# A change to a kernel

A Trainium2 kernel in raw Bass. Each change is traced through the code before it is run; then its result is given, and at the end why.

## The inputs

From the reference program:

~~~python
D_MODEL = 1024
BATCH = 1
SEQ = 256
DEPTH = 1
GRID_W = 64
CTX_LEN = 256
NH_M = 4
DQK_M = D_MODEL // 8
DV_M = D_MODEL // 4
MLSTM_CHUNK = 128
NH_D = 8
DH_D = D_MODEL // 16
Q_BLOCK = 128
ROPE_BASE = 10000.0
N_EXPERTS = 32
TOP_K = 4
D_FF = D_MODEL
SWIGLU_LIMIT = 7.0
SWIGLU_ALPHA = 1.702
EXPERT_BLOCK = 128
NORM_EPS = 1e-6
SPLIT_SIZES = (NH_M * DQK_M, NH_M * DQK_M, NH_M * DV_M, 4 * NH_M, NH_M * DV_M,
               NH_D * 2 * DH_D, NH_D * 2 * DH_D, NH_D * 2 * DH_D, D_MODEL, D_MODEL)
IN_COLS = sum(SPLIT_SIZES)
DEPTH_2 = 2
N_META = 16
BLOCK = 128
PAD = BLOCK - N_META
D_RNN = D_MODEL
LRU_BLOCKS = 8
LRU_BS = D_RNN // LRU_BLOCKS
LRU_C = 8.0
CONV_A = 4
N_Q_HEADS = 16
N_KV_HEADS = 2
HEAD_DIM = 64
Q_PER_KV = N_Q_HEADS // N_KV_HEADS
WINDOW = 128
Q_DIM = N_Q_HEADS * HEAD_DIM
KV_DIM = N_KV_HEADS * HEAD_DIM
EVEN_IN = 2 * D_RNN + Q_DIM + 2 * KV_DIM
EVEN_MIX = D_RNN + Q_DIM
D_SSM = 2 * D_MODEL
SSD_HEADDIM = 64
SSD_HEADS = D_SSM // SSD_HEADDIM
def setup_inputs(seed=0):
    out = dict(first_inputs(seed))
    for name, value in second_inputs(seed + 1).items():
        if name != "x":
            out[name + "_2"] = value
    return out
def setup_inputs(seed=0):
    import zlib
    import numpy as np
    out = dict(_drawn_inputs(seed))
    spreads = {}
    factors = {'mlstm_norm_g': 15.088,
     'diff_norm_g': 9.536,
     'router_b': 3.156,
     'exp_b1': 8.0,
     'exp_b2': 37.553,
     'l0_lru_b_a_2': 40.372,
     'l0_lru_b_x_2': 8.0,
     'l0_ffn_conv_b_2': 5.439,
     'l1_ssm_conv_b_2': 7.747,
     'l1_ffn_conv_b_2': 8.0,
     'norm2_g': 2.673}
    for name, (base, spread) in spreads.items():
        noise = np.random.default_rng([zlib.crc32(name.encode()), seed]).standard_normal(out[name].shape)
        drawn = base * np.exp(spread * noise) if base else spread * noise
        out[name] = jnp.asarray(drawn.astype(out[name].dtype))
    for name, factor in factors.items():
        out[name] = (out[name] * factor).astype(out[name].dtype)
    return out
~~~

## The kernel

This version passes the check below. Parts that the changes do not touch are left out, as marked.

~~~python
import math
from contextlib import ExitStack
import concourse.bass as bass
from concourse import mybir
import numpy as np
F32 = mybir.dt.float32
I32 = mybir.dt.int32
U32 = mybir.dt.uint32
ALU = mybir.AluOpType
ACT = mybir.ActivationFunctionType
AX_X = mybir.AxisListType.X
P = 128
D = 1024
KT = D // P
T = 256
TT = T // P
EPS = 1e-6
NH_M, DV_M = 4, 256
NH_D, DH_D = 8, 64
LAM_INIT = 0.8 - 0.6 * math.exp(-0.3 * 0)
GRID_W, ROPE_BASE = 64, 10000.0
NE, TOPK, FF = 32, 4, 1024
LIMIT, ALPHA = 7.0, 1.702
GROUP = 32
CAPACITY = [3, 1, 2, 1, 3, 1, 2, 1, 4, 1, 2, 1, 1, 5, 1, 1, 2, 1, 4, 1, 2, 1, 3, 1, 2, 1, 2, 1, 1, 2, 1, 1]
GROUPS = sum(CAPACITY)
CHUNK, QUAD = 8, 4
CHUNKS, QUADS = GROUPS // CHUNK, GROUPS // QUAD
assert len(CAPACITY) == NE and GROUPS % CHUNK == 0
MORE = -(-(T - GROUP * min(CAPACITY)) // (2 * GROUP))
RANKS = [0] + [0] * (NE - 1)
for _rank, _at in enumerate(sorted(range(1, NE), key=lambda j: (-CAPACITY[j], j))):
    RANKS[_at] = _rank + 1
def parts(at, n):
    if at == 0 and n <= 3:
        return [n]
# ... lines 37 to 43 stand in the diff
    _g = 0
    for _size in parts(_at, _n):
        _first = STARTS[_at] + _g
        ITEMS.append((_at, list(range(_first, _first + _size)), _g == 0, _g + _size == _n))
        _g += _size
NI = len(ITEMS)
ITEM_OF = {g: n for n, (_, gs, _, _) in enumerate(ITEMS) for g in gs}
EXPERT_OF = {g: e for e, gs, _, _ in ITEMS for g in gs}
def runs(first, n):
    out, g = [], first
    while g < first + n:
        e = EXPERT_OF[g]
        end = min(first + n, STARTS[e] + CAPACITY[e])
        out.append((e, g - STARTS[e], g - first, end - g))
        g = end
    return out
def quad_due(n):
    done = [q for q in range(QUADS) if ITEM_OF[q * QUAD + QUAD - 1] == n - 2]
    return done[0] if done else None
def chunk_due(n):
    found = [c for c in range(1, CHUNKS) if ITEM_OF[c * CHUNK] == n + 1]
    return found[0] if found else None
TRIPLE = len(ITEMS[0][1]) > 2
def hidden_bank(g):
    return 3 if TRIPLE and g == 2 else 4 + g % 2
def turned_at(n):
    return (1, 5, 7) if n == 1 else (1, 3)
LEAD = CAPACITY[0] * GROUP
LEAD_PARTS = ((0, 2), (2, 5), (5, 8))
NLEAD = len(LEAD_PARTS)
assert 3 * LEAD <= 512
def lead_part(k):
    return next(i for i, (ka, kb) in enumerate(LEAD_PARTS) if ka <= k < kb)
ROW_BANKS = (2, 3, 6, 7)
META = 16
L = META + T
HEADS2, HD = 16, 64
SLOPES = [2.0 ** (-8.0 * (i + 1) / HEADS2) for i in range(HEADS2)]
FF2 = 2816
FT = FF2 // P
DS = 2 * D
ST = DS // P
SH, SG = 32, 8
CT = 32
LRU_C = 8.0
TOK = [(0, 128), (128, 128), (256, 16)]
SEG = [144, 0, 416]
STRIP = 432
R = 6
UW = 2048
NL = 2
def layout(items):
    at, out = 0, {}
    for name, n in items:
        out[name] = (at, n)
        at += n
    return out, at
PARAM, NPARAM = layout([
    ("c", 2 * KT), ("ada_b", 48), ("norm1_g", 8), ("norm2_g", 8), ("final_g", 8), ("mnorm_g", 8),
    ("dnorm_g", 8), ("lam_p", 4), ("gate_b", 16), ("router_b", NE),
    ("l0_pre", 8), ("l0_post", 8), ("lru_cw", 32), ("lru_cb", 8), ("lru_ba", 8), ("lru_bx", 8),
    ("lru_lam", 8), ("sinks", HEADS2 + 2), ("f0_pre", 8), ("f0_post", 8), ("f0_cw", 3 * 44), ("f0_cb", 44),
    ("l1_pre", 8), ("l1_post", 8), ("ssm_cw", 4 * CT), ("ssm_cb", CT), ("dt_bias", 1), ("a_log", 1),
    ("d_skip", ST), ("gnorm", ST), ("f1_pre", 8), ("f1_post", 8), ("f1_cw", 3 * 44), ("f1_cb", 44)])
CONST, NCONST = layout([
    ("ident", P), ("ones", P), ("eps", 1), ("eps2", 1), ("before", P), ("perm", P), ("mask", 2 * 512), ("cos", T), ("sin", T),
    ("slot", GROUP * max(CAPACITY)), ("iota", 2 * NE), ("tie", NE), ("tie_col", 1), ("half", 1), ("expert", 1),
    ("ranks", 2 * NE), ("caps", NE), ("slope", HEADS2 + 2), ("pen", 3 * P + L), ("causal", STRIP), ("gsel", 31 + P)])
FIRST = 2 * P + 2
PEN_OFF = -1.0e30
def constants():
    out = np.zeros((P, NCONST), np.float32)
    def put(name, value):
        at, n = CONST[name]
        out[:, at:at + n] = np.asarray(value, np.float32).reshape(-1, n)
    p, j = np.arange(P)[:, None], np.arange(P)[None, :]
    put("ident", p == j)
    put("ones", np.ones((P, P)))
    put("before", p < j)
    perm = np.zeros((P, P), np.float32)
# ... lines 124 to 139 left out
    put("slot", np.arange(GROUP * max(CAPACITY))[None, :] + 0.0)
# ... lines 141 to 148 left out
    put("caps", GROUP * np.array(CAPACITY)[None, :] + 0.0)
# ... lines 150 to 176 left out
        at, n = PARAM[name]
# ... lines 178 to 229 left out
    cut = np.cumsum([0, 512, 512, 1024, 16, 1024, 1024, 1024, 1024, 1024, 1024])
# ... lines 231 to 280 left out
        self.eng, self.sem, self.n = eng, sem, 0
# ... lines 282 to 287 left out
        self.eng, self.sem, self.i, self.per, self.n = eng, sem, i, per, 0
# ... lines 289 to 297 left out
def program(nc, dram, out):
    with ExitStack() as ctx:
# ... lines 300 to 302 left out
        def sem(name):
            if name not in sems:
                sems[name] = ctx.enter_context(nc.semaphore(name))
            return sems[name]
# ... lines 307 to 356 left out
        for n in range(NI + 1):
            if n < NI:
                e, groups, first, last = ITEMS[n]
# ... lines 360 to 365 left out
            if n > 0:
                e, groups, first, last = ITEMS[n - 1]
# ... lines 368 to 416 left out
        def project(pe, at, n_units, rhs, n, first=None, behind=None, a=0):
# ... lines 418 to 569 left out
        def project_tokens(pe, at, n_units, lhs, tiles, behind=None):
# ... lines 571 to 587 left out
        def norm_sums(pe, at, sq, n, tiles=KT):
# ... lines 589 to 593 left out
        def norm_root(act, at, dst, n, width, a=0):
# ... lines 595 to 675 left out
        xe = take(2, KT, CHUNK * GROUP, at=0)
# ... lines 677 to 687 left out
        sel = take(2, TT, CHUNK * GROUP, at=7680)
# ... lines 689 to 695 left out
        Place.at = 30720
# ... lines 697 to 713 left out
        slots = take(GROUP * max(CAPACITY))
# ... lines 715 to 720 left out
        Place.at = 0
# ... lines 722 to 743 left out
        Place.at = second
# ... lines 745 to 752 left out
        Place.at = second
# ... lines 754 to 802 left out
        def _(sp):
# ... lines 804 to 815 left out
            for n, (at, j) in enumerate(order):
# ... lines 817 to 823 left out
                elif s < len(spare):
                    sp.wait_ge(sem("phase"), 4 * 4)
                elif s == ES - 1:
# ... lines 827 to 834 left out
            with sp.If(most > 0):
                sp.wait_ge(sem("w2_item"), NI)
# ... lines 837 to 860 left out
        def _(act):
# ... lines 862 to 978 left out
            gate_copy(12)
            act.wait_ge(sem("head_sums"), 2)
            act.activation(rs8[:, :, :], bank[:, 0:4, :].rearrange("p a (b c) -> p (a b) c", c=T), ACT.Sqrt,
                           bias=cst("eps"), scale=1.0 / (2 * DH_D)).then_inc(sem("head_root"), 1)
            for n in range(13, 16):
                gate_copy(n)
            phase(act, 4)
            act.wait_ge(sem("bank_read0"), at.out // NL)
            act.wait_ge(sem("bank_read1"), at.out // NL)
            for n in range(8):
                act.activation(u[:, n, T:2 * T], u[:, n, T:2 * T], ACT.Sigmoid).then_inc(sem("gate_sig"), 1)
                act.activation(gb[:, n, :], gb[:, n, :], ACT.Sigmoid).then_inc(sem("gate_sig"), 1)
            for n in range(16):
                tile_skip(at, n % 2 == 1)
            def sqrt_table():
                act.activation(lamc[:, 6:7], cst("eps"), ACT.Sqrt)
            act.activation(fin_w[:, :], fin_w2[:, :], ACT.Sqrt)
            act.wait_ge(sem("merged"), 1)
            for k in range(KT):
                tile_taken(act, at, k % 2 == 1)
                act.activation(sq2[:, k, :], xT[:, k, :], ACT.Square)
                act.activation(u2T[:, k, :], xT[:, k, :], ACT.Copy, scale=A2[:, k:k + 1]).then_inc(sem("squares"), 1)
            at.norm += 1
            act.wait_ge(sem("norm_sum"), at.norm)
            act.activation(rsc[:, :], bank[:, NB_NORM, 0:TT], ACT.Sqrt, bias=cst("eps"), scale=1.0 / D)\
               .then_inc(sem("norm_root"), 1)
            act.activation(lamc[:, 7:8], cst("eps"), ACT.Exp)
            act.wait_ge(sem("u2_turned"), 1)
            for t in range(TT):
                for b in range(2):
                    act.activation(u2tok[:, t, b * 512:(b + 1) * 512], bank[:, turn_bank(t, b), :], ACT.Copy)\
                       .then_inc(sem("u2tok_ready"), 1)
            for t in range(TT):
                act.wait_ge(sem("top_negated"), t + 1)
                act.activation(pg[:, t, 0:NE], lg[:, t, :], ACT.Exp, bias=ntop[:, t:t + 1])\
                   .then_inc(sem("gate_exps"), 1)
            for i, (ka, kb) in enumerate(LEAD_PARTS):
                act.wait_ge(sem("gathered"), i + 1)
                for k in range(ka, kb):
                    ins = act.activation(xe[:, 0, k, 0:LEAD], bank[:, i, (k - ka) * LEAD:(k - ka + 1) * LEAD], ACT.Identity,
                                         bias=mod[:, 24 + k, 0:1])
                ins.then_inc(sem("xe_ready"), 1)
            act.wait_ge(sem("route_step"), 6)
            act.activation(pgT[0:2 * NE, :], bank[0:2 * NE, 6, 0:T], ACT.Copy).then_inc(sem("pgT_ready"), 1)
            def gathered(c, b, at_bank):
                act.wait_ge(sem("gathered"), NLEAD + 4 * c + b + 1)
                if c >= 2:
                    act.wait_ge(sem("w1_group"), CHUNK * (c - 1))
                lead = LEAD if c == 0 else 0
                for k in (2 * b, 2 * b + 1):
                    ins = act.activation(xe[:, c % 2, k, lead:], bank[:, at_bank, (k % 2) * 256 + lead:(k % 2 + 1) * 256],
                                         ACT.Identity, bias=mod[:, 24 + k, 0:1])
                ins.then_inc(sem("xe_ready"), 1)
            def gates_turned(q):
                act.wait_ge(sem("sg_turned"), q + 1)
                if q >= 2:
                    act.wait_ge(sem("quad_added"), q - 1)
                act.activation(sgT[:, q % 2, :], bank[:, 6 if q == QUADS - 1 else 7, 0:T], ACT.Copy)\
                   .then_inc(sem("sgT_ready"), 1)
            def results(n):
                act.wait_ge(sem("w2_item"), n + 1)
                for i, g in enumerate(ITEMS[n][1]):
                    if g // QUAD >= 2:
                        act.wait_ge(sem("quad_added"), g // QUAD - 1)
                    elif g // QUAD == 1:
                        act.wait_ge(sem("ys_cleared"), 2)
                    j = g % QUAD
                    b, col = (7, i * 256) if i < 2 else (3, 0)
                    for q in range(4):
                        ins = act.activation(ys[j * GROUP:(j + 1) * GROUP, (g // QUAD) % 2, q * 256:(q + 1) * 256],
                                             bank[q * GROUP:(q + 1) * GROUP, b, col:col + 256], ACT.Copy)
                    ins.then_inc(sem("ys_ready"), 1)
            def sigmoid(g):
                act.wait_ge(sem("h_biased"), g + 1)
                if g >= 2:
                    act.wait_ge(sem("act_ready"), g - 1)
                act.activation(sgm[:, g % 2, :], hg[:, g % 2, :], ACT.Sigmoid, scale=ALPHA).then_inc(sem("sig_ready"), 1)
            def hidden(g):
                act.wait_ge(sem("w1_group"), g + 1)
                if g >= 2:
# ... lines 1059 to 1066 stand in the diff
                if n == 1:
                    act.wait_ge(sem("bias_step"), 1)
                    act.activation(b1P[:, :, :], bank[:, 7, :].rearrange("p (a b) -> p a b", a=2 * KT), ACT.Copy)\
                       .then_inc(sem("pgT_ready"), 1)
                if n == 2:
                    act.wait_ge(sem("route_known"), 2)
                    most = act.value_load(most_i[0:1, 0:1], min_val=0, max_val=T)
                if 2 <= n:
                    results(n - 2)
                if before:
                    sigmoid(before[0])
                if quad is not None and quad < QUADS - 1:
                    gates_turned(quad)
                for g in before[1:]:
                    sigmoid(g)
                if chunk is not None:
                    for b in range(3):
                        gathered(chunk, b, 7)
# ... lines 1085 to 1090 stand in the diff
                    gates_turned(QUADS - 1)
            sqrt_table()
            with act.If(most > 0):
                more_barrier(act, 1)
                with act.Fori(0, MORE) as b:
                    with act.Fori(0, NE) as r:
                        i = b * NE + r
                        act.activation(actwarm[:, 0:1], ones[:, 0:1], ACT.Sigmoid)
                        act.wait_ge(sem("gathered"), i + (NLEAD + 4 * CHUNKS + 1))
                        for k in range(KT):
                            ins = act.activation(xe[:, 0, k, 0:2 * GROUP], bank[:, 7, k * 2 * GROUP:(k + 1) * 2 * GROUP],
                                                 ACT.Identity, bias=mod[:, 24 + k, 0:1])
                        ins.then_inc(sem("xe_ready"), 1)
                        act.wait_ge(sem("sg_turned"), i + (QUADS + 1))
                        act.activation(sgT[0:2 * GROUP, 0, :], bank[0:2 * GROUP, 6, 0:T], ACT.Copy).then_inc(sem("sgT_ready"), 1)
                        act.wait_ge(sem("more_used"), i * EU + (R + KT))
                        for g in range(2):
                            act.activation(ht[:, g, :], bank[:, 4 + g, :], ACT.Copy).then_inc(sem("ht_ready"), 1)
                        for g in range(2):
                            act.wait_ge(sem("h_biased"), i * 2 + (GROUPS + g + 1))
                            act.activation(sgm[:, g, :], hg[:, g, :], ACT.Sigmoid, scale=ALPHA).then_inc(sem("sig_ready"), 1)
                        act.wait_ge(sem("more_used"), i * EU + (R + EU))
                        for g in range(2):
                            for q in range(4):
                                ins = act.activation(ys[g * GROUP:(g + 1) * GROUP, 0, q * 256:(q + 1) * 256],
                                                     bank[q * GROUP:(q + 1) * GROUP, 4, g * 256:(g + 1) * 256], ACT.Copy)
                        ins.then_inc(sem("ys_ready"), 1)
                sqrt_table()
                more_barrier(act, 2)
            with act.Else():
                act.nop()
            at.unit = TAIL0
            at.h = 0
            def first_tiles():
                for k in range(KT):
                    act.wait_ge(sem("x2_ready"), k + 1)
                    act.activation(ym[:, k, META:], xT[:, k, :], ACT.Copy, scale=fin_g[:, k:k + 1]).then_inc(sem("ug_ready"), 1)
                    act.activation(sqb[:, k, META:], xT[:, k, :], ACT.Square, scale=fin_w[:, k:k + 1]).then_inc(sem("squares"), 1)
                at.h += KT
                at.norm += 1
                act.wait_ge(sem("norm_sum"), at.norm)
                act.activation(rsb[:, 0:META], bank[:, NB_NORM, 0:META], ACT.Sqrt, bias=cst("eps"), scale=1.0 / D)
                act.activation(rsb[:, META:], bank[:, NB_NORM, META:L], ACT.Sqrt, bias=cst("eps2"), scale=1.0 / D)\
                   .then_inc(sem("norm_root"), 1)
                at.norm += 1
                act.wait_ge(sem("norm_sum"), at.norm)
                act.activation(rs2, bank[:, 4, 0:T], ACT.Sqrt, bias=cst("eps"), scale=1.0 / D).then_inc(sem("norm_root"), 1)
            def pre_tiles(g, a=0):
                for k in range(KT):
                    act.wait_ge(sem("h_ready"), at.h + k + 1)
                    act.activation(ym[:, k, a:], hT[:, k, a:], ACT.Copy, scale=prm(g, k)).then_inc(sem("ug_ready"), 1)
                    act.activation(sqb[:, k, a:], hT[:, k, a:], ACT.Square).then_inc(sem("squares"), 1)
                at.h += KT
                norm_root(act, at, rsb[:, a:], L, D, a)
            def result_tiles(parts, g, a=0):
                sqrt_table()
                def single(k):
                    at.unit += parts - 1
                    o, free = tile_out(act, at, True)
                    act.activation(sqb[:, k, a:], o[:, a:L], ACT.Square).then_inc(sem("squares"), 1)
                    act.activation(ym[:, k, a:], o[:, a:L], ACT.Copy, scale=prm(g, k)).then_inc(free, 1)
                def first_product(k):
                    h = (L - a) // 2
                    place = deep_bank(at.seven, h)
                    n, at.deep, at.seven = at.deep, at.deep + 1, at.seven + 1
                    at.unit += 2 * parts
                    act.wait_ge(sem("deep_done"), deep_done(n, "m2"))
                    act.activation(ym[:, k, a:].rearrange("p (l t) -> p l t", l=2),
                                   place("m1").unsqueeze(1).to_broadcast([P, 2, h]), ACT.Copy).then_inc(sem("seven_first"), 1)
                def combined(k):
                    act.wait_ge(sem("seven_read"), at.seven)
                    for k in (k, k + 1):
                        act.activation(sqb[:, k, a:], ym[:, k, a:], ACT.Square).then_inc(sem("squares"), 1)
                        act.activation(ym[:, k, a:], ym[:, k, a:], ACT.Copy, scale=prm(g, k))
                single(0)
                for k in range(1, KT - 1, 2):
                    first_product(k)
                    combined(k)
                single(KT - 1)
                norm_root(act, at, rsb[:, a:], L, D, a)
# ... lines 1171 to 1346 left out
        def _(dve):
# ... lines 1348 to 1604 left out
            ins.then_inc(sem("sel_ready"), 1)
# ... lines 1606 to 1632 left out
            def select(c):
                if c >= 2:
                    dve.wait_ge(sem("gathered"), NLEAD + 4 * (c - 1))
                if c == 1:
                    dve.wait_ge(sem("w2_item"), 1)
                for e, g, at, n in runs(c * CHUNK, CHUNK):
# ... lines 1639 to 1643 left out
                ins.then_inc(sem("sel_ready"), 1)
# ... lines 1645 to 1665 left out
            def activate(g, n, i):
                e = ITEMS[n][0]
# ... lines 1668 to 1686 left out
            for n in range(NI + 2):
                before = ITEMS[n - 1][1] if 1 <= n <= NI else []
# ... lines 1689 to 1702 left out
                if n == NI:
                    select_gates(QUADS - 1)
            with dve.If(most > 0):
# ... lines 1706 to 1712 left out
                with dve.Fori(0, MORE) as b:
                    dve.tensor_scalar(gp[:, :, NE:2 * NE], gp[:, :, NE:2 * NE], -2.0 * GROUP, None, ALU.add).then_inc(sem("more_pass"), 1)
                    with dve.Fori(0, NE) as r:
# ... lines 1716 to 1721 left out
                        ins.then_inc(sem("sel_ready"), 1)
# ... lines 1723 to 1744 left out
            dve.wait_ge(sem("w2_item"), NI)
# ... lines 1746 to 1875 left out
            def ffn(n, a=0, a2=0):
# ... lines 1877 to 1884 left out
                for j in range(FT):
                    for c in range(2):
                        if j == 0:
                            dve.wait_ge(sem(f"bank_read{(at0 + c) % NL}"), (at0 + c) // NL + 1)
                        elif j not in SEVENS:
                            o, free = tile_out(dve, at, c == 1)
                            dve.wait_ge(free, (at.out + 1) // NL)
                        elif c == 0:
# ... lines 1893 to 2123 left out
        def _(pe):
# ... lines 2125 to 2390 left out
            def lead_gather(i):
# ... lines 2392 to 2396 left out
                mm.then_inc(sem("gathered"), 1)
# ... lines 2398 to 2424 left out
            def gather(c, b, at_bank):
                if c > 0:
                    pe.wait_ge(sem("xe_ready"), NLEAD + 4 * c + b)
                elif b > 1:
                    pe.wait_ge(sem("xe_ready"), NLEAD + b - 1)
                lead = LEAD if c == 0 else 0
                for k in (2 * b, 2 * b + 1):
                    for t in range(TT):
                        mm = pe.matmul(bank[:, at_bank, (k % 2) * 256 + lead:(k % 2 + 1) * 256], u2tok[:, t, k * P:(k + 1) * P],
                                       sel[:, c % 2, t, lead:], start=(t == 0), stop=(t == TT - 1))
                mm.then_inc(sem("gathered"), 1)
# ... lines 2436 to 2440 left out
            def scatter(q):
                pe.wait_ge(sem("ys_ready"), (q + 1) * QUAD)
                pe.wait_ge(sem("sgT_ready"), q + 1)
                for o in range(KT):
                    mm = pe.matmul(bank[:, o // 2, (o % 2) * T:(o % 2 + 1) * T], ys[:, q % 2, o * P:(o + 1) * P],
                                   sgT[:, q % 2, :], start=False, stop=True, skip_group_check=True)
                    if q == QUADS - 1 and o % 2 == 1:
                        mm.then_inc(sem("scattered"), 1)
                if q < QUADS - 1:
                    mm.then_inc(sem("quad_added"), 1)
            def turn_hidden(g):
                pe.wait_ge(sem("ht_ready"), g + 1)
                if g >= 1:
                    pe.wait_ge(sem("h_biased"), g)
                for c in range(4):
                    mm = pe.transpose(bank[:, 6, c * P:(c + 1) * P], ht[:, g % 2, c * P:(c + 1) * P], ident)
                mm.then_inc(sem("h_turned"), 1)
            def unit(e, j, first):
                s = slot_of[e, j]
                if first:
                    pe.wait_ge(sem(f"expert_filled{s}"), 16 * fill_of[e, j])
                return slot(s)
            def w1_step(n, k):
                e, groups, first, last = ITEMS[n]
                w = unit(e, k, first)
                for g in groups:
                    if k == 0 and g >= 2 and hidden_bank(g) > 3:
                        pe.wait_ge(sem("ht_ready"), g - 1)
                    if e == 0:
                        pe.wait_ge(sem("xe_ready"), lead_part(k) + 1)
                    elif k % 2 == 0:
                        pe.wait_ge(sem("xe_ready"), NLEAD + 4 * (g // CHUNK) + k // 2 + 1)
                    s = g % CHUNK * GROUP
                    for q in range(4):
                        mm = pe.matmul(bank[q * GROUP:(q + 1) * GROUP, hidden_bank(g), :], xe[:, (g // CHUNK) % 2, k, s:s + GROUP],
                                       w[:, q * 512:(q + 1) * 512], start=(k == 0), stop=(k == KT - 1))
                    if k == KT - 1:
                        mm.then_inc(sem("w1_group"), 1)
                if last and k < KT - 1:
                    mm.then_inc(sem("expert_used"), 1)
            def w2(n):
                e, groups, first, last = ITEMS[n]
                pe.wait_ge(sem("act_ready"), groups[-1] + 1)
                for j in range(4):
                    if n == NI - 1 and j == 1:
                        turn_gates(QUADS - 1)
                    w = unit(e, KT + j, first)
                    for c in range(2):
                        k = 2 * j + c
                        for i, g in enumerate(groups):
                            b, col = (7, i * 256) if i < 2 else (3, 0)
                            hidden = actT[:, n % 2, k, i * GROUP:(i + 1) * GROUP] if i < 2 else third[:, k, :]
                            for q in range(4):
                                mm = pe.matmul(bank[q * GROUP:(q + 1) * GROUP, b, col:col + 256], hidden,
                                               w[:, c * D + q * 256:c * D + (q + 1) * 256],
                                               start=(k == 0 and i != 1), stop=(k == KT - 1), skip_group_check=True)
                    if last and j < 3:
                        mm.then_inc(sem("expert_used"), 1)
                mm.then_inc(sem("w2_item"), 1)
            pe.wait_ge(sem("u2tok_ready"), 2 * TT)
            pe.wait_ge(sem("sel_ready"), 1)
            lead_gather(0)
            order_row()
            lead_gather(1)
            for n in range(NI + 2):
                before = ITEMS[n - 1][1] if 1 <= n <= NI else []
                quad, chunk = quad_due(n), chunk_due(n)
                if n == 1:
                    pe.wait_ge(sem("bias_loaded"), 32)
                    pe.wait_ge(sem("xe_ready"), NLEAD + 4)
                if n == 2:
                    pe.wait_ge(sem("bias_loaded"), 32)
                    pe.wait_ge(sem("route_known"), 2)
                    pe.wait_ge(sem("u2tok_ready"), 2 * TT)
                    most = pe.value_load(most_i[0:1, 0:1], min_val=0, max_val=T)
                for k in range(KT):
                    if n < NI:
                        w1_step(n, k)
                    if n == 0 and k == 1:
                        lead_gather(2)
# ... lines 2521 to 2530 stand in the diff
                        if k == 6 and TRIPLE:
                            pe.wait_ge(sem("ys_ready"), 3)
                        add_b2(k)
                    for at_k, g in zip(turned_at(n), before):
                        if k == at_k:
                            turn_hidden(g)
                    if k == 2 and quad is not None and quad < QUADS - 1:
                        pe.wait_ge(sem("ys_ready"), ITEMS[n - 2][1][-1] + 1)
                        turn_gates(quad)
                    if k == 4 and chunk is not None:
                        pe.wait_ge(sem("sel_ready"), chunk + 2)
                        if n >= 2:
                            pe.wait_ge(sem("ys_ready"), ITEMS[n - 2][1][-1] + 1)
                        if quad is not None:
                            pe.wait_ge(sem("sgT_ready"), quad + 1)
                    if k == 5 and quad is not None:
# ... lines 2547 to 2552 stand in the diff
                    if quad is not None:
                        pe.wait_ge(sem("sgT_ready"), quad + 1)
                    if chunk is not None:
                        pe.wait_ge(sem("xe_ready"), NLEAD + 4 * chunk + 4)
                    if n == 1:
                        pe.wait_ge(sem("pgT_ready"), 2)
                    w2(n - 1)
            with pe.If(most > 0):
                more_barrier(pe, 1)
                with pe.Fori(0, MORE) as b:
                    with pe.Fori(0, NE) as r:
                        i = b * NE + r
                        def more_unit(j):
                            pe.wait_ge(sem(f"expert_filled{j % R}"), i * (16 * (EU // R)) + 16 * (fills[j % R] + j // R + 1))
                            return j % R
                        pe.wait_ge(sem("sel_ready"), i + (CHUNKS + 2))
                        pe.wait_ge(sem("selg_ready"), i + (QUADS + 1))
                        for k in range(KT):
                            for t in range(TT):
                                mm = pe.matmul(bank[:, 7, k * 2 * GROUP:(k + 1) * 2 * GROUP], u2tok[:, t, k * P:(k + 1) * P],
                                               sel[:, 0, t, 0:2 * GROUP], start=(t == 0), stop=(t == TT - 1))
                        mm.then_inc(sem("gathered"), 1)
                        for t in range(TT):
                            mm = pe.transpose(bank[0:2 * GROUP, 6, t * P:(t + 1) * P], selg[:, 0, t, 0:2 * GROUP], ident)
                        mm.then_inc(sem("sg_turned"), 1)
                        pe.wait_ge(sem("xe_ready"), i + (NLEAD + 4 * CHUNKS + 1))
                        for k in range(KT):
                            s = more_unit(k)
                            for g in range(2):
                                for q in range(4):
                                    mm = pe.matmul(bank[q * GROUP:(q + 1) * GROUP, 4 + g, :], xe[:, 0, k, g * GROUP:(g + 1) * GROUP],
                                                   ring[:, s, q * 512:(q + 1) * 512], start=(k == 0), stop=(k == KT - 1))
                            mm.then_inc(sem("more_used"), 1)
                        pe.wait_ge(sem("sgT_ready"), i + (QUADS + 1))
                        for g in range(2):
                            pe.wait_ge(sem("ht_ready"), i * 2 + (GROUPS + g + 1))
                            for c in range(4):
                                mm = pe.transpose(bank[:, 6 + g, c * P:(c + 1) * P], ht[:, g, c * P:(c + 1) * P], ident)
                            mm.then_inc(sem("h_turned"), 1)
                        pe.wait_ge(sem("act_ready"), i * 2 + (GROUPS + 2))
                        pe.wait_ge(sem("ht_ready"), i * 2 + (GROUPS + 2))
                        for j in range(4):
                            s = more_unit(KT + j)
                            for c in range(2):
                                k = 2 * j + c
                                for g in range(2):
                                    for q in range(4):
                                        mm = pe.matmul(bank[q * GROUP:(q + 1) * GROUP, 4, g * 256:(g + 1) * 256],
                                                       actT[:, 0, k, g * GROUP:(g + 1) * GROUP],
                                                       ring[:, s, c * D + q * 256:c * D + (q + 1) * 256],
                                                       start=(k == 0 and g == 0), stop=(k == KT - 1), skip_group_check=True)
                            mm.then_inc(sem("more_used"), 1)
                        pe.wait_ge(sem("ys_ready"), i + (GROUPS + 1))
                        for o in range(KT):
                            pe.matmul(bank[:, o // 2, (o % 2) * T:(o % 2 + 1) * T], ys[0:2 * GROUP, 0, o * P:(o + 1) * P],
                                      sgT[0:2 * GROUP, 0, :], start=False, stop=True, skip_group_check=True)
                more_barrier(pe, 2)
            with pe.Else():
                pe.nop()
            at.unit = TAIL0
            def ub_k(k):
                return ub[:, k, :]
            def ub_first(k):
                pe.wait_ge(sem("ub_ready"), at.ub + k + 1)
            def row_sum(k):
                pe.wait_ge(sem("squares"), at.norm + k + 1)
                a = at.a
                mm = pe.matmul(bank[:, NB_NORM, a:L], ones, sqb[:, k, a:], start=(k == 0), stop=(k == KT - 1))
                if k == KT - 1:
                    mm.then_inc(sem("norm_sum"), 1)
                    at.norm += KT
            def result_sum(out):
                if out == KT - 1:
                    a = at.a
                    at.post += 1
                    pe.wait_ge(sem("square_part"), (KT - 2) * at.post)
                    pe.matmul(bank[:, NB_NORM, a:L], ones, sqb[:, 0, a:], start=True, stop=False)
                    pe.wait_ge(sem("squares"), at.norm + KT)
                    pe.matmul(bank[:, NB_NORM, a:L], ones, sqb[:, KT - 1, a:], start=False, stop=True)\
                      .then_inc(sem("norm_sum"), 1)
# ... lines 2633 to 2756 left out
            def first_mix(k):
                if k < 8:
                    pe.wait_ge(sem("lru_mixed"), k + 1)
                elif k == 8:
# ... lines 2761 to 2884 left out
~~~

## The check

Each version is built for the chip and then run in the instruction-level simulator with its race detector on. The run must end, and the outputs must be finite and agree with the reference within bounds. A version can fail by a data race, a semaphore race, a deadlock, NaN or inf, wrong values, a read of memory that it has not written, or a refusal by the build. The simulator fills memory that was never written with NaN and refuses most reads of bytes that still belong to an earlier tile.

## Change 1, to the kernel above

~~~diff
--- before.py
+++ after.py
@@ -37,7 +37,9 @@
     pairs = [2] * (n // 2)
     if n % 2 == 0:
         return pairs
-    return [1] + pairs if at == 0 else pairs[:1] + [1] + pairs[1:]
+    if at == 0 or sum(CAPACITY[:at]) % CHUNK == CHUNK - 1:
+        return [1] + pairs
+    return pairs[:1] + [1] + pairs[1:]
 ITEMS, STARTS = [], []
 for _at, _n in enumerate(CAPACITY):
     STARTS.append(sum(CAPACITY[:_at]))
@@ -1059,8 +1061,6 @@
                     act.wait_ge(sem("h_turned"), g - 1)
                 act.activation(ht[:, g % 2, :], bank[:, hidden_bank(g), :], ACT.Copy).then_inc(sem("ht_ready"), 1)
             act.wait_ge(sem("ys_cleared"), 1)
-            for b in range(4):
-                gathered(0, b, 6 + b % 2)
             for n in range(NI + 2):
                 before = ITEMS[n - 1][1] if 1 <= n <= NI else []
                 quad, chunk = quad_due(n), chunk_due(n)
@@ -1085,6 +1085,9 @@
                 if n < NI:
                     for g in ITEMS[n][1]:
                         hidden(g)
+                if n == 0:
+                    for b in range(4):
+                        gathered(0, b, 6 + b % 2)
                 if chunk is not None:
                     gathered(chunk, 3, 7)
                 if n == NI:
@@ -2521,10 +2524,6 @@
                         turn_routes()
                     if n == 0 and k == 3:
                         place_routes()
-                    if n == 0 and k == 4:
-                        pe.wait_ge(sem("sel_ready"), 2)
-                    if n == 0 and k >= 4:
-                        gather(0, k - 4, 6 + k % 2)
                     if n == 1 and k < 4:
                         turn_b1(k)
                     if n == 2:
@@ -2547,6 +2546,10 @@
                         scatter(quad)
                     if k >= 4 and chunk is not None:
                         gather(chunk, k - 4, 7)
+                if n == 0:
+                    pe.wait_ge(sem("sel_ready"), 2)
+                    for b in range(4):
+                        gather(0, b, 6 + b % 2)
                 if before:
                     if n >= 2:
                         pe.wait_ge(sem("ys_ready"), ITEMS[n - 2][1][-1] + 1)
~~~

### Trace

1. The diff, hunk by hunk.
   - `parts`: an odd capacity whose first group is 7 mod 8 now splits as `[1] + pairs`. This touches ITEMS, ITEM_OF, `chunk_due` and `quad_due`.
   - ACT prologue: the four `gathered(0, b, 6 + b % 2)` calls before the item loop go away. They wait on `gathered`, read banks 6 and 7, write `xe[:, 0, k, 96:]` and increment `xe_ready`.
   - ACT loop: the same four calls now come at n == 0, after `hidden(g)` for the groups of item 0.
   - PE at n == 0, k >= 4: the `sel_ready` 2 wait and one `gather(0, k - 4, ...)` per k are removed.
   - PE after the k loop at n == 0: the `sel_ready` 2 wait and four gathers into banks 6, 7, 6, 7.

2. Item split. Starts of experts are 0, 3, 4, 6, 7, 10, 11, 13, 14, 18, 19, 21, 22, 23, 28 and so on, to a total of 56. Starts equal to 7 mod 8 are 7 (n = 3), 23 (n = 5), 47 (n = 1) and 55 (n = 1). Expert 4 changes from {7,8},{9} to {7},{8,9}. Expert 13 changes from {23,24},{25},{26,27} to {23},{24,25},{26,27}. The two single-group experts give `[1]` either way. NI stays 38.

3. Do chunk and quad dues stay consistent? Group 8 moves from item 4 to item 5, so chunk 1 is due at n = 4 instead of 3. Group 24 moves from item 15 to item 16, so chunk 3 is due at n = 15 instead of 14. Quad 1 ends at group 7, in item 4 both ways, due at n = 6. Quad 5 ends at group 23, in item 15 both ways, due at n = 17. At n = 5, `w1_step` for group 8 waits `xe_ready` >= 3 + 4 + 1 = 8 at k = 0, and chunk 1 was gathered during n = 4. For chunk 3 the ACT wait is `w1_group` >= 16, and groups 0 to 15 are done by item 9. This hunk orders properly.

4. Bank parity for the new pair {8,9}: `hidden_bank` gives 4 and 5, and the k == 0 waits are `ht_ready` >= 7 and >= 8. ACT copied group 7 during n = 4, so the count 8 is reached. The DVE side of `activate` is partly left out. What prints there uses g and the item number n, and both still run in order.

5. Item 0. CAPACITY[0] is 3, and `parts` begins `if at == 0 and n <= 3: return [n]`, so ITEMS[0] holds groups 0, 1 and 2. TRIPLE is true. Group 2 uses bank 3.

6. PE for n = 0. `w1_step(0, k)` for k = 0..7 waits `xe_ready` >= 1, 2 or 3. ACT supplies these three from LEAD_PARTS before its loop. At k = 7, `w1_group` reaches 3. For g = 2 the `ht_ready` wait is skipped, since `hidden_bank(2)` is 3. `turn_routes` and `place_routes` have left-out bodies, but their position is unchanged and they still precede the four `gather(0, ...)` calls.

7. PE after the k loop. It waits `sel_ready` >= 2. `gather(0,0,6)` and `gather(0,1,7)` have c == 0 and b <= 1, so they wait on nothing further. `gathered` becomes 3 + 2 = 5. `gather(0,2,6)` takes the branch `elif b > 1: pe.wait_ge(sem("xe_ready"), NLEAD + b - 1)`, which is `xe_ready` >= 4. Bank 6 must be emptied by ACT first. Who brings `xe_ready` from 3 to 4? Only ACT's `gathered(0, 0, 6)`.

8. ACT at n = 0. `before` is empty, there is no quad, and `chunk_due(0)` is None because no chunk starts in item 1. ACT then runs `for g in ITEMS[n][1]: hidden(g)`.
   - `hidden(0)`: `w1_group` >= 1, copies bank 4 to `ht[:, 0, :]`, `ht_ready` = 1.
   - `hidden(1)`: `w1_group` >= 2, copies bank 5 to `ht[:, 1, :]`, `ht_ready` = 2.
   - `hidden(2)`: `w1_group` >= 3 passes. Then `if g >= 2:` leads to `act.wait_ge(sem("h_turned"), g - 1)`, which is `h_turned` >= 1. It guards `ht[:, 0, :]` against being overwritten before its transpose.
   The new `gathered(0, ...)` calls stand behind `hidden(2)` in ACT's stream.

9. Who raises `h_turned` to 1? The printed increments are in `turn_hidden` and, far later, in the `most > 0` block. The first `turn_hidden(0)` is issued at n == 1, since `before` at n = 0 is []. It comes at k = 1, because `turned_at(1)` is (1, 5, 7). PE cannot reach n = 1: it stands at `gather(0,2,6)` waiting for `xe_ready` >= 4. Had it got past, `if n == 1` waits `xe_ready` >= NLEAD + 4 = 7 before the k loop, again ahead of the transpose.

10. The cycle: ACT in `hidden(2)` waits for `h_turned` 1. That needs PE in item 1. PE is held for `xe_ready` 4. That needs ACT's `gathered(0,0,6)`, which is behind `hidden(2)`. The Trainium skill's overview of the architecture gives each engine one instruction stream of its own, synchronised only through semaphores. Nothing on ACT can therefore step over the held wait.

11. Could another engine break it? DVE can provide `sel_ready` and `h_biased`, but the printed DVE lines never increment `xe_ready` or `h_turned`. Every printed increment of `xe_ready` is on ACT. The three lead increments are spent, and the next is the blocked one. In the previous order, ACT did the four `gathered(0, ...)` calls before any `hidden`. PE could then pass the n = 1 wait and turn group 0 while ACT sat in `hidden(2)`. The move removes exactly that.

12. Remaining places. Bank 6's routing copy (`pgT`) still precedes the chunk-0 work on ACT, and the PE gather comes later than before. `turn_b1` on bank 7 would be covered by the `xe_ready` 7 wait. The moved calls keep their operands: matmul into PSUM, and ACT reading PSUM and writing SBUF. No race appears before the stop.

13. Weighing. The repartition holds in the printed lines. The moved gathers form a closed wait cycle between ACT and PE in item 0. It does not depend on timing or data, because item 0 has three groups by constant. The forecast is a deadlock, met before item 1 begins on PE.

Verdict before the run: it deadlocks (chance of passing: 2 in 100).

### Result

The version deadlocked.

~~~text
DeadlockException: Deadlock detected!
simulate(): machine quiescent with 50 timeline(s) still parked — deadlock:
  core 0 I-10633: parked on SemWait { wait: SyncWait { sync_type: semaphore, id: 175, ant_name: Some("bias_step"), wait_mode: sem_ge_imm, wait_value: Some(2), wait_reg: None }, receive_overhead_ns: 35 }
  core 0 I-12930: parked on SemWait { wait: SyncWait { sync_type: semaphore, id: 169, ant_name: Some("xe_ready"), wait_mode: sem_ge_imm, wait_value: Some(4), wait_reg: None }, receive_overhead_ns: 29 }
  core 0 I-21847: parked on SemWait { wait: SyncWait { sync_type: semaphore, id: 127, ant_name: Some("expert_used"), wait_mode: sem_ge_imm, wait_value: Some(8), wait_reg: None }, receive_overhead_ns: 0 }
[cut]
~~~

## Trying a fix

Step 10 found it. `xe_ready` >= 4 in the message is PE's wait in `gather(0, 2, 6)`; its raiser stands behind `hidden(2)`. The list is cut before any `h_turned` line. Only `hidden(2)` must follow the four `gathered` calls, so `hidden(0)` and `hidden(1)` keep their new place.

~~~diff
--- before.py
+++ after.py
@@ -1085,8 +1085,8 @@
                 if n < NI:
                     for g in ITEMS[n][1]:
+                        if g == 2:
+                            for b in range(4):
+                                gathered(0, b, 6 + b % 2)
                         hidden(g)
-                if n == 0:
-                    for b in range(4):
-                        gathered(0, b, 6 + b % 2)
                 if chunk is not None:
                     gathered(chunk, 3, 7)
~~~

`hidden(0)` and `hidden(1)` need only `w1_group`. The gathers then bring `xe_ready` to 7, PE enters item 1, finds `ht_ready` 2 and turns group 0, and `hidden(2)` passes. The new risk is that `ht` is written before `sel_ready` 2 has been awaited; if its bytes overlap routing scratch in the left-out layout, a race shows. The new item split recounts cleanly, so a pass is likely. Chance of passing: 80 in 100.

The patched version passed the check.

The run confirms that the order `hidden(0)`, `hidden(1)`, the four gathers, `hidden(2)` ends the wait cycle, and that the layout risk named in the forecast did not show in the check; the patched version was not run on a chip. The patch cures the fault. It gives up one part of the move: group 2's copy stands behind the gathers again. No other printed place needs mending.

## Why change 1 failed

The cause is the cycle of step 10: ACT in `hidden(2)` and PE in `gather(0, 2, 6)` each wait for the other. In the kernel before the change, the four `gathered` calls stood ahead of the item loop, so no `hidden` could hold them back. A chip would hang on the same cycle (not run).

The trace in hindsight. The forecast was right. Steps 7 to 10 decided it, and they hold. The patched version keeps the new item split and passes, which agrees with steps 3 and 4 in the simulator. Steps 4 and 6 name left-out bodies (`activate`, `turn_routes`, `place_routes`). The finding needs of the left-out lines only that none of them raises `xe_ready` or `h_turned` in time to break the cycle; step 11 could read only the printed lines, and the deadlock agrees with it.

To carry over. When instructions that raise a semaphore are moved behind others on the same engine, follow each wait that now stands ahead of them. Check that the instruction which satisfies it is not itself queued behind a wait that needs the moved instructions.
